# A change to a kernel

A Trainium2 kernel in Tile. Each change is traced through the code before it is run; then its result is given, and at the end why.

## The inputs

From the reference program:

~~~python
D_MODEL = 1024
BATCH = 1
SEQ = 2048
DEPTH = 1
D_INNER = 2 * D_MODEL
M_WIDTH = D_INNER // 2
M_HEADS = 4
M_DV = M_WIDTH // M_HEADS
M_DQK = M_DV // 2
M_QK = M_HEADS * M_DQK
M_CHUNK = 128
GATE_CAP = 15.0
S_WIDTH = D_INNER - M_WIDTH
S_HEADDIM = 64
S_HEADS = S_WIDTH // S_HEADDIM
S_GROUPS = 2
S_STATE = 128
S_CONV = 4
S_CHUNK = 128
S_CONV_CH = S_WIDTH + 2 * S_GROUPS * S_STATE
EPS = 1e-6
IN_SIZES = (M_QK, M_QK, M_WIDTH, M_HEADS, M_HEADS, M_WIDTH, M_WIDTH, S_WIDTH, S_CONV_CH, S_HEADS)
D_IN_PROJ = sum(IN_SIZES)
SPLIT_POINTS = tuple(int(p) for p in np.cumsum(IN_SIZES)[:-1])
kernel_name = "hymba_mlstm_ssd_parallel_heads"
_first_inputs = setup_inputs
~~~

The reference program's inputs, by name, type and shape:

~~~text
x: float32 [1, 2048, 1024]
norm_w: float32 [1, 1024]
w_in: float32 [1, 1024, 6680]
b_igate: float32 [1, 4]
b_fgate: float32 [1, 4]
conv_w: float32 [1, 1536, 4]
conv_b: float32 [1, 1536]
dt_bias: float32 [1, 16]
a_log: float32 [1, 16]
d_skip: float32 [1, 16]
mlstm_norm_w: float32 [1, 1024]
ssd_norm_w: float32 [1, 1024]
w_out: float32 [1, 2048, 1024]
final_norm_w: float32 [1024]
~~~

## The kernel

This version passes the check below. Parts that the changes do not touch are left out, as marked.

~~~python
import math
from contextlib import ExitStack
import concourse.bass as bass
import concourse.tile as tile
from concourse import mybir
from concourse._compat import with_exitstack
from concourse.masks import make_identity
F32 = mybir.dt.float32
F32R = mybir.dt.float32r
BF16 = mybir.dt.bfloat16
AF = mybir.ActivationFunctionType
ALU = mybir.AluOpType
PSUM = bass.MemoryType.PSUM
DRAM = bass.MemoryType.DRAM
P = 128
DM = 1024
KT = DM // P
SEQ = 2048
TB = 512
NTB = SEQ // TB
NCH = TB // P
NBLK = SEQ // P
SUP = 2 * TB
NSUP = SEQ // SUP
MH = 4
DV = 256
SH = 16
SG = 2
HPG = SH // SG
HD = 64
GW = HPG * HD
CAP = 15.0
EPS = 1e-6
OFF_Q, OFF_K, OFF_V, OFF_I, OFF_O, OFF_ZM, OFF_ZS, OFF_X, OFF_DT = (
    0, 512, 1024, 2048, 2056, 3080, 4104, 5128, 6664)
OFF_B = OFF_X + 1024
OFF_C = OFF_B + 256
NG = 24
NEG = -1.0e30
NV = DV + 2
QS = float(P) ** -0.5
LOG1P = [2.0 / (2 * i + 1) for i in range(8)]
PHASES = ["h0", "g0", "h1", "h2", "h3", "g1"]
RNAMES = ["R11", "R21", "T2", "T3", "T1", "R22", "T4"]
USE = ["L11", "L12", "S2", "S3", "S1", "S4", "L22"]
def bc(ap, n):
    return ap.unsqueeze(len(ap.shape)).broadcast_to(list(ap.shape) + [n])
def pair_cols(ph):
    n = int(ph[1])
    if ph[0] == "h":
        return [("oz", 0, OFF_O + n * DV, OFF_ZM + n * DV),
                ("oz", 1, OFF_O + n * DV + P, OFF_ZM + n * DV + P),
                ("raw", 2, OFF_V + n * DV, OFF_V + n * DV + P),
                ("raw", 0, OFF_Q + n * P, OFF_K + n * P)]
    return [("conv", 2, OFF_X + n * GW, OFF_X + n * GW + P),
            ("conv", 4, OFF_X + n * GW + 2 * P, OFF_X + n * GW + 3 * P),
            ("conv", 0, OFF_B + n * P, OFF_C + n * P),
            ("zs", 6, OFF_ZS + n * GW, OFF_ZS + n * GW + P),
            ("zs", 8, OFF_ZS + n * GW + 2 * P, OFF_ZS + n * GW + 3 * P)]
@with_exitstack
def hybrid_layer(ctx, tc, x, norm_w, w_in, b_igate, b_fgate, conv_w, conv_b, dt_bias,
# ... lines 62 to 66 left out
    dram = ctx.enter_context(tc.tile_pool(name="dram", bufs=1, space=DRAM))
    cst = ctx.enter_context(tc.tile_pool(name="cst", bufs=1))
    psp = ctx.enter_context(tc.tile_pool(name="psp", bufs=4, space=PSUM))
    psr = ctx.enter_context(tc.tile_pool(name="psr", bufs=4, space=PSUM))
    sml = ctx.enter_context(tc.tile_pool(name="sml", bufs=1))
    main = ctx.enter_context(tc.tile_pool(name="main", bufs=1))
    def pj_tile():
        return psp.tile([P, TB], F32, tag="pj", name="pj")
    def rc_tile():
        return psr.tile([P, TB], F32, tag="rc", name="rc")
    def mk(shape, tag, bufs, nm, dt=F32):
        small = shape[-1] < 128 and len(shape) < 4 and math.prod(shape[1:]) < 100
        return (sml if small else main).tile(shape, dt, tag=tag, name=nm, bufs=bufs)
    def ot(nm, n=1024):
        return mk([P, SUP + 16], "o", 4, nm)[:, 0:n]
    def wt_(nm):
        return mk([P, 1024], "w", 3, nm)
    def tt_(nm):
        return mk([P, 1024], "t", 1, nm)
    def r2(nm, n=512):
        return mk([P, n], "r2", 7, nm)
    def r1(nm, n=NV):
        return mk([P, 272], "r1", 5, nm)[:, 0:n]
    def r5(nm, n=P):
        return mk([P, n], "r5", 9, nm)
    ident = cst.tile([P, P], F32, name="ident")
    make_identity(nc, ident)
    ones = cst.tile([P, P], F32, name="ones")
    nc.vector.memset(ones, 1.0)
    tri = cst.tile([P, P], F32, name="tri")
    nc.gpsimd.affine_select(out=tri, in_=ones, pattern=[[1, P]], compare_op=ALU.is_ge,
                            fill=0.0, base=0, channel_multiplier=-1)
    maskneg = cst.tile([P, P], F32, name="maskneg")
    nc.vector.tensor_scalar(maskneg, tri, -NEG, NEG, op0=ALU.mult, op1=ALU.add)
    mhalf = cst.tile([P, 1], F32, name="mhalf")
    nc.vector.memset(mhalf, -0.5)
    lns = cst.tile([P, 16], F32, name="lns")[:, 0:1]
    nc.vector.memset(lns, math.log(QS))
    gbias = cst.tile([P, NG], F32, name="gbias")
    abc = cst.tile([P, SH], F32, name="abc")
    dcol = cst.tile([P, SG, HPG // 2], F32, name="dcol")
    cw = cst.tile([P, 12, 4], F32, name="cw")
    cb = cst.tile([P, 12], F32, name="cb")
    nwo = cst.tile([P, 16], F32, name="nwo")
    nwc = cst.tile([P, KT], F32, name="nwc")
    halo = cst.tile([P, 12, 3], F32, name="halo")
    nc.vector.memset(halo, 0.0)
    mcar = cst.tile([MH, 1], F32, name="mcar")
    nc.vector.memset(mcar, 0.0)
    def load_consts():
        nc.sync.dma_start(gbias[:, 0:4], b_igate[0].partition_broadcast(P))
        nc.sync.dma_start(gbias[:, 4:8], b_fgate[0].partition_broadcast(P))
        nc.sync.dma_start(gbias[:, 8:24], dt_bias[0].partition_broadcast(P))
        nc.sync.dma_start(abc, a_log[0].partition_broadcast(P))
        nc.scalar.activation(abc, abc, AF.Exp)
        nc.vector.tensor_scalar_mul(abc, abc, -1.0)
        for i in range(2):
            nc.sync.dma_start(dcol[i * HD:(i + 1) * HD],
                              d_skip[0].rearrange("(g r i) -> i g r", g=SG, i=2)[i].partition_broadcast(HD))
        nc.sync.dma_start(cw, conv_w[0].rearrange("(t p) k -> p t k", p=P))
        nc.sync.dma_start(cb, conv_b[0].rearrange("(t p) -> p t", p=P))
        nc.sync.dma_start(nwo[:, 0:8], mlstm_norm_w[0].rearrange("(t p) -> p t", p=P))
        nc.sync.dma_start(nwo[:, 8:16], ssd_norm_w[0].rearrange("(t p) -> p t", p=P))
        nc.sync.dma_start(nwc, norm_w[0].rearrange("(t p) -> p t", p=P))
        nc.vector.tensor_scalar_mul(cw, cw, 0.5)
        nc.vector.tensor_scalar_mul(cb, cb, 0.5)
        nc.vector.tensor_scalar_mul(nwo[:, 0:8], nwo[:, 0:8], 0.25 * float(DV) ** 0.5)
        nc.vector.tensor_scalar_mul(nwo[:, 8:16], nwo[:, 8:16], 0.5)
    hd = [[dram.tile([P, 6, SUP], F32, name=f"hd{s}_{h}") for h in range(MH)] for s in range(NSUP)]
    gd = [[dram.tile([P, 10, SUP], F32, name=f"gd{s}_{g}") for g in range(SG)] for s in range(NSUP)]
    mixd = [[dram.tile([P, 8, P], F32, name=f"mix{j}_{c}") for c in range(NBLK)] for j in range(2)]
    mrowd = [dram.tile([2, MH, TB], F32, name=f"mrow{b}") for b in range(NTB)]
    arowd = [dram.tile([NCH, SH, P], F32, name=f"arow{b}") for b in range(NTB)]
    sumd = {}
    ymd = [dram.tile([P, DM], F32, name=f"ym{c}") for c in range(NBLK)]
    S = {}
    clock = [0]
    due = []
    hsd = {o: dram.tile([P, 2, 4, TB], F32, name="hs" + o) for o in RNAMES}
    cd = [dram.tile([P, NV], F32, name=f"cd{h}") for h in range(MH)]
    hdd = [dram.tile([P, GW], F32, name=f"hdd{g}") for g in range(SG)]
    wsd = [{o: dram.tile([P, 2, 4, TB], F32, name=f"ws{j}{o}") for o in RNAMES} for j in range(2)]
    S = {}
    clock = [0]
    due = []
    def later(n, fn):
        due.append((clock[0] + n, fn))
    def tick(n=1):
        clock[0] += n
        for t, fn in list(due):
            if t <= clock[0]:
                due.remove((t, fn))
                fn()
    def lview(ops, names, hi, lo):
        for i, o in enumerate(names):
            ops[o] = tuple(t[:, i * 512:(i + 1) * 512].rearrange("p (k c) -> p k c", k=4) for t in (hi, lo))
    def split(nm, src, n, ops, names):
        if n == 1024:
            hi, lo = (mk([P, n], "lw", 6, nm + k, F32R) for k in "hl")
        else:
            hi, lo = (mk([P, n], "lh", 3, nm + k, F32R) for k in "hl")
        nc.scalar.copy(hi, src)
        nc.vector.tensor_sub(lo, src, hi.bitcast(F32))
        lview(ops, names, hi, lo)
    def left_sums(ops, a, b, save=None):
        s = wt_("ls")
        nc.vector.tensor_add(s[:, 0:512], b[:, 0:512], b[:, 512:])
        split("la", a, 1024, ops, ["L11", "L12"])
        nc.vector.tensor_sub(s[:, 512:], s[:, 0:512], a[:, 0:512])
        yield
        split("lb", s, 1024, ops, ["S1", "S2"])
        nc.vector.tensor_sub(a[:, 0:512], a[:, 0:512], b[:, 0:512])
        nc.vector.tensor_sub(a[:, 512:], a[:, 512:], s[:, 512:])
        if save is not None:
            nc.sync.dma_start(save[:, 0, :], s)
        split("lc", b[:, 512:], 512, ops, ["L22"])
        yield
        split("ld", a, 1024, ops, ["S3", "S4"])
        if save is not None:
            nc.sync.dma_start(save[:, 1, :], a)
        yield
    def left_w(ops, s, ca, cb_):
        def wcols(c, r0=0):
            return w_in[r0:, c:c + P].rearrange("(k p) c -> p k c", p=P)
        a = wt_("wa")
        nc.sync.dma_start(a.rearrange("p (k c) -> p k c", k=8), wcols(ca))
        if s == 0:
            b = wt_("wb")
            nc.sync.dma_start(b.rearrange("p (k c) -> p k c", k=8), wcols(cb_))
            yield
            d = sumd[ca] = dram.tile([P, 2, 1024], F32, name=f"sum{ca}")
            yield from left_sums(ops, a, b, d)
            return
        s12 = wt_("s12")
        nc.sync.dma_start(s12, sumd[ca][:, 0, :])
        s34 = wt_("s34")
        nc.sync.dma_start(s34, sumd[ca][:, 1, :])
        yield
        split("la", a, 1024, ops, ["L11", "L12"])
        yield
        split("lb", s12, 1024, ops, ["S1", "S2"])
        l22 = r2("l22")
        nc.sync.dma_start(l22.rearrange("p (k c) -> p k c", k=4), wcols(cb_, 512))
        yield
        split("ld", s34, 1024, ops, ["S3", "S4"])
        split("lc", l22, 512, ops, ["L22"])
        yield
    def left_mix(ops, j, c):
        t = [wt_("mx0"), wt_("mx1")]
        for i in range(2):
            nc.sync.dma_start(t[i].rearrange("p (k c) -> p k c", k=8), mixd[j][c + i])
        yield
        yield from left_sums(ops, *t)
    def product(ps, L, R, start):
        lh, ll = L
        rh, rl = R
        for k in range(4):
            for n, (l, r) in enumerate(((lh, rh), (lh, rl), (ll, rh))):
                nc.tensor.matmul(ps, lhsT=l[:, k, :], rhs=r[:, k, :], start=start and k + n == 0,
                                 stop=k == 3 and n == 2, skip_group_check=True)
    def strassen(L, R, oa, ob, copy):
        pa = pj_tile()
        product(pa, L["L11"], R["R11"], True)
        nc.scalar.copy(oa[0], pa)
        yield
        ps = pj_tile()
        product(ps, L["L12"], R["R21"], True)
        nc.vector.tensor_add(oa[0], ps, oa[0])
        yield
        product(pa, L["S2"], R["T2"], False)
        nc.scalar.copy(ob[0], pa)
        yield
        pd = pj_tile()
        product(pd, L["S3"], R["T3"], True)
        yield
        product(pa, L["S1"], R["T1"], False)
        nc.scalar.copy(ob[1], pa)
        nc.vector.tensor_add(ob[1], pd, ob[1])
        yield
        product(pa, L["S4"], R["R22"], False)
        copy(oa[1], pa)
        yield
        product(pd, L["L22"], R["T4"], False)
        nc.vector.tensor_add(ob[0], pd, ob[0])
    def halves(t, o=0):
        return t[:, o:o + TB], t[:, o + TB:o + SUP]
    def evac_copy(dst, ps):
        nc.scalar.copy(dst, ps)
    def pair(L, R, s, ph, kind, j):
        n = int(ph[1])
        if kind == "conv":
            a, b = ot("ca", SUP + 3), ot("cbt", SUP + 3)
            yield from strassen(L, R, halves(a, 3), halves(b, 3), evac_copy)
            for i, raw in enumerate((a, b)):
                t = (8 + 2 * i + n) if j == 0 else n * 4 + j - 2 + i
                nc.scalar.copy(raw[:, 0:3], halo[:, t, :])
                nc.scalar.copy(halo[:, t, :], raw[:, SUP:SUP + 3])
                dst = tt_("cd")
                nc.scalar.activation(dst, raw[:, 0:SUP], AF.Identity, scale=cw[:, t, 0:1],
                                     bias=cb[:, t:t + 1])
                for q in range(1, 4):
                    nc.vector.scalar_tensor_tensor(dst, raw[:, q:q + SUP], cw[:, t, q:q + 1], dst,
                                                   op0=ALU.mult, op1=ALU.add)
                nc.scalar.activation(raw[:, 0:SUP], dst, AF.Tanh)
                nc.vector.scalar_tensor_tensor(raw[:, 0:SUP], raw[:, 0:SUP], 1.0, dst, op0=ALU.add, op1=ALU.mult)
                nc.sync.dma_start(gd[s][n][:, j + i, :], raw[:, 0:SUP])
            yield
            return
        a, b = ot("oa"), ot("ob")
        if kind == "oz":
            def first(dst, ps):
                nc.scalar.activation(dst, ps, AF.Tanh, scale=0.5)
            yield from strassen(L, R, halves(a), halves(b), first)
            nc.scalar.activation(a[:, 0:TB], a[:, 0:TB], AF.Tanh, scale=0.5)
            t = tt_("tz")
            nc.scalar.activation(t, b, AF.Tanh, scale=0.5)
            nc.vector.scalar_tensor_tensor(b, a, 1.0, b, op0=ALU.add, op1=ALU.mult)
            nc.vector.scalar_tensor_tensor(b, t, 1.0, b, op0=ALU.add, op1=ALU.mult)
            nc.sync.dma_start(hd[s][n][:, 4 + j, :], b)
        elif kind == "raw":
            yield from strassen(L, R, halves(a), halves(b), evac_copy)
            nc.sync.dma_start(hd[s][n][:, j, :], a)
            nc.sync.dma_start(hd[s][n][:, j + 1, :], b)
        else:
            yield from strassen(L, R, halves(a), halves(b), evac_copy)
            for i, z in enumerate((a, b)):
                t = tt_("tz")
                nc.scalar.activation(t, z, AF.Tanh, scale=0.5)
                nc.vector.scalar_tensor_tensor(z, t, 1.0, z, op0=ALU.add, op1=ALU.mult)
                nc.sync.dma_start(gd[s][n][:, j + i, :], z)
        yield
    def out_pair(L, R, j, c):
        a, b = ot("oa"), ot("ob")
        yield from strassen(L, R, halves(a), halves(b), evac_copy)
        for i, t in enumerate((a, b)):
            ct = c + i
            xt = tt_("xr")
            nc.sync.dma_start(xt, x[ct * P:(ct + 1) * P, :] if j == 0 else ymd[ct])
            if j == 0:
                nc.gpsimd.tensor_add(t, t, xt)
                nc.sync.dma_start(ymd[ct], t)
                continue
            (nc.gpsimd if i == 0 else nc.vector).tensor_add(t, t, xt)
            sq = mk([P, 1], "fsq", 2, "fsq")
            nc.scalar.activation(xt, t, AF.Square, accum_out=sq)
            nc.gpsimd.tensor_scalar(sq, sq, 1.0 / DM, EPS, op0=ALU.mult, op1=ALU.add)
            nc.gpsimd.tensor_tensor(sq, sq, mhalf, op=ALU.pow)
            nc.vector.scalar_tensor_tensor(t, t, sq, S["fw"], op0=ALU.mult, op1=ALU.mult)
            nc.sync.dma_start(out[ct * P:(ct + 1) * P, :], t)
        yield
    def right_tile(o):
        return tuple(mk([P, 4, TB], o + k, 1, o + k, F32R) for k in "hl")
    def refill(o, d):
        rt = right_tile(o)
        for i in range(2):
            nc.sync.dma_start(rt[i].bitcast(F32), d[o][:, i])
        return rt
    def halves_out(src, dst):
        t = mk([P, 2, 512], "t", 1, "hl", F32R)
        nc.scalar.copy(t[:, 0, :], src)
        nc.vector.tensor_sub(t[:, 1, :], src, t[:, 0, :].bitcast(F32))
        dst(t.bitcast(F32))
    def tok_norm(r0, nwb, t):
        nc.sync.dma_start(t, x[r0:r0 + P, :])
        ss = mk([P, 1], "ss", 4, "ss")
        jk = mk([P, DM], "r2", 7, "jk", BF16)
        nc.scalar.activation(jk, t, AF.Square, accum_out=ss)
        nc.gpsimd.tensor_scalar(ss, ss, 1.0 / DM, EPS, op0=ALU.mult, op1=ALU.add)
        nc.gpsimd.tensor_tensor(ss, ss, mhalf, op=ALU.pow)
        if nwb is not None:
            nc.vector.scalar_tensor_tensor(t, t, ss, nwb, op0=ALU.mult, op1=ALU.mult)
        else:
            nc.scalar.activation(t, t, AF.Copy, scale=ss)
    def tok_turn(t):
        q = []
        for kh in range(2):
            ps = rc_tile()
            for k in range(4):
                nc.tensor.transpose(ps[:, k * P:(k + 1) * P], t[:, (kh * 4 + k) * P:(kh * 4 + k + 1) * P], ident)
            q.append(ps)
        return q
    def start_h():
        R = {o: right_tile(o) for o in RNAMES}
        nwb = wt_("nwb")
        nc.sync.dma_start(nwb, norm_w[0].partition_broadcast(P))
        xs = []
        def put(o, c, src):
            hi, lo = (t[:, :, c * P:(c + 1) * P] for t in R[o])
            v = src.rearrange("p (k c) -> p k c", k=4)
            nc.scalar.copy(hi, v)
            nc.vector.tensor_sub(lo, v, hi.bitcast(F32))
        for c in range(NCH):
            xs.append(ot("xs"))
            tok_norm(c * P, nwb, xs[c])
            q = tok_turn(xs[c])
            put("R11", c, q[0])
            put("R21", c, q[1])
        yield R
        for c in range(NCH):
            xt = tt_("xt") if c % 2 == 0 else mk([P, HPG, P], "e4", 1, "xt").rearrange("p a b -> p (a b)")
            tok_norm(TB + c * P, nwb, xt)
            q2 = tok_turn(xt)
            q1 = tok_turn(xs[c])
            t12, t1, t2 = r2("t12"), r2("t1"), r2("t2")
            nc.scalar.copy(t12, q2[0])
            nc.vector.tensor_sub(t1, t12, q1[0])
            nc.vector.tensor_sub(t2, q2[1], t1)
            put("T2", c, t2)
            nc.vector.tensor_sub(t12, q2[1], t12)
            put("T3", c, t12)
            put("T1", c, t1)
            put("R22", c, q2[1])
            nc.vector.tensor_sub(t2, q1[1], t2)
            put("T4", c, t2)
        yield R
    def sums_out(q, dst):
        def put(o, t):
            halves_out(t, lambda v: dst(o, v))
        put("R11", q[0, 0])
        yield
        nc.vector.tensor_sub(q[0, 0], q[0, 1], q[0, 0])
        put("T1", q[0, 0])
        yield
        nc.vector.tensor_sub(q[0, 1], q[1, 1], q[0, 1])
        put("T3", q[0, 1])
        yield
        nc.vector.tensor_sub(q[0, 0], q[1, 1], q[0, 0])
        put("T2", q[0, 0])
        yield
        put("R22", q[1, 1])
        yield
        put("R21", q[1, 0])
        yield
        nc.vector.tensor_sub(q[1, 0], q[1, 0], q[0, 0])
        put("T4", q[1, 0])
        yield
    def next_h():
        for c in range(NCH):
            d = slice(c * P, (c + 1) * P)
            e = mk([P, HPG, P], "e4", 1, "qe").rearrange("p a b -> p (a b)")
            q = {(0, 0): e[:, 0:TB], (1, 0): e[:, TB:]}
            for i in range(2):
                if i:
                    for kh in range(2):
                        q[kh, 1] = mk([P, 6, P], "g3", 2, "qg").rearrange("p a b -> p (a b)")[:, 0:TB]
                xt = tt_("xt")
                tok_norm(SUP + i * TB + c * P, None, xt)
                for _ in range(4):
                    yield
                ps = tok_turn(xt)
                for kh in range(2):
                    for k in range(4):
                        m = slice(k * P, (k + 1) * P)
                        nc.scalar.activation(q[kh, i][:, m], ps[kh][:, m], AF.Copy,
                                             scale=nwc[:, kh * 4 + k:kh * 4 + k + 1])
            yield
            def dst(o, v):
                for i in range(2):
                    nc.sync.dma_start(hsd[o][:, i, :, d], v[:, i, :].rearrange("p (k c) -> p k c", k=4))
            yield from sums_out(q, dst)
    def next_w():
        for j in range(2):
            for k in range(4):
                e = mk([P, HPG, P], "e4", 1, "we").rearrange("p a b -> p (a b)")
                q = {(0, 0): e[:, 0:TB], (1, 0): e[:, TB:]}
                for b in range(2):
                    q[b, 1] = mk([P, 6, P], "g3", 2, "wg").rearrange("p a b -> p (a b)")[:, 0:TB]
                for a in range(2):
                    r = j * 8 + a * 4 + k
                    for b in range(2):
                        u = q[a, b]
                        nc.sync.dma_start(u, w_out[r * P:(r + 1) * P, b * TB:(b + 1) * TB])
                        nc.scalar.activation(u, u, AF.Copy, scale=nwo[:, r:r + 1])
                yield
                def dst(o, v):
                    nc.sync.dma_start(wsd[j][o][:, :, k, :], v)
                yield from sums_out(q, dst)
    def gates_mm(s, R):
        wg = r2("wg", 4 * 4 * NG)
        wv = wg.rearrange("p (o k c) -> p o k c", o=4, k=4)
        for o in range(2):
            for c0, w, o0 in ((OFF_I, 8, 0), (OFF_DT, SH, 8)):
                nc.sync.dma_start(wv[:, o, :, o0:o0 + w],
                                  w_in[o * 512:(o + 1) * 512, c0:c0 + w].rearrange("(k p) c -> p k c", p=P))
        nc.vector.tensor_add(wv[:, 2], wv[:, 0], wv[:, 1])
        nc.vector.tensor_scalar_mul(wv[:, 3], wv[:, 0], -1.0)
        wh = mk([P, 1024], "t", 1, "wgs", F32R) if s else mk([P, 6, P], "g3", 2, "wgs", F32R).rearrange("p a b -> p (a b)")
        hi, lo = wh[:, 0:16 * NG], wh[:, 16 * NG:32 * NG]
        nc.scalar.copy(hi, wg)
        nc.vector.tensor_sub(lo, wg, hi.bitcast(F32))
        hv, lv = (t.rearrange("p (o k c) -> p o k c", o=4, k=4) for t in (hi, lo))
        for i, jobs in enumerate((((0, "R11"), (1, "R21")), ((2, "R22"), (3, "T3")))):
            ps = rc_tile()
            for n, (o, r) in enumerate(jobs):
                rh, rl = R[r]
                for k in range(4):
                    p = ps[0:NG, :]
                    nc.tensor.matmul(p, lhsT=hv[:, o, k, :], rhs=rh[:, k, :], start=n == 0 and k == 0, stop=False)
                    nc.tensor.matmul(p, lhsT=hv[:, o, k, :], rhs=rl[:, k, :], start=False, stop=False)
                    nc.tensor.matmul(p, lhsT=lv[:, o, k, :], rhs=rh[:, k, :], start=False, stop=n == 1 and k == 3)
            g = r2("graw") if s else mk([P, 6, P], "g3", 2, "graw").rearrange("p a b -> p (a b)")[:, 0:TB]
            nc.scalar.copy(g[0:NG, :], ps[0:NG, :])
            S["graw", 2 * s + i] = g
            yield
    def gates(b):
        def gt(nm):
            return r5(nm, NCH * 20)
        g24 = S.pop(("graw", b))
        ps = rc_tile()
        for c in range(NCH):
            nc.tensor.transpose(ps[:, c * NG:(c + 1) * NG], g24[0:NG, c * P:(c + 1) * P], ident[0:NG, 0:NG])
        graw = r5("graw2", NCH * NG)
        gv = graw.rearrange("p (c n) -> p c n", n=NG)
        nc.vector.tensor_tensor(gv, ps[:, 0:NCH * NG].rearrange("p (c n) -> p c n", n=NG),
                                gbias.unsqueeze(1).broadcast_to([P, NCH, NG]), op=ALU.add)
        yf, th, e, z = gt("y"), gt("th"), gt("ge"), gt("gz")
        li = mk([P, NCH, MH], "li", 2, "li")
        y = yf.rearrange("p (c n) -> p c n", n=20)
        thv = th[:, 0:NCH * 8].rearrange("p (c n) -> p c n", n=8)
        nc.scalar.activation(thv, gv[:, :, 0:8], AF.Tanh, scale=1.0 / CAP)
        nc.vector.tensor_scalar_mul(li, thv[:, :, 0:4], CAP)
# ... lines 488 to 499 left out
        nc.vector.scalar_tensor_tensor(pl, pl, LOG1P[0], z, op0=ALU.add, op1=ALU.mult)
        sp = mk([P, NCH, 20], "sp", 4, "sp")
        nc.vector.scalar_tensor_tensor(sp.rearrange("p c n -> p (c n)"), yf, 0.0, pl,
                                       op0=ALU.max, op1=ALU.add)
# ... lines 504 to 506 left out
        nc.vector.tensor_mul(cs[:, :, 4:20], sp[:, :, 4:20],
                             abc.unsqueeze(1).broadcast_to([P, NCH, SH]))
        yield
        ps = rc_tile()
        n = NCH * 20
        nc.tensor.matmul(ps[:, 0:n], lhsT=tri, rhs=csf, start=True, stop=True)
        nc.tensor.matmul(ps[:, 128:128 + n], lhsT=ones, rhs=csf, start=True, stop=True)
        cum = mk([P, NCH, 20], "cum", 4, "cum")
        nc.vector.tensor_copy(cum.rearrange("p c n -> p (c n)"), ps[:, 0:n])
        totf = gt("tot")
# ... lines 517 to 519 left out
        ps = rc_tile()
        for c in range(NCH):
            nc.tensor.transpose(ps[0:SH, c * P:(c + 1) * P], cum[:, c, 4:20], ident)
        aT = r2("aT")[0:SH, :]
        nc.vector.tensor_copy(aT, ps[0:SH, :])
        nc.sync.dma_start(arowd[b].rearrange("c h l -> h c l"), aT.rearrange("h (c l) -> h c l", l=P))
        rows = []
        for src in (lambda c: cs[:, c, 0:4], lambda c: li[:, c, :], lambda c: cum[:, c, 0:4]):
            ps = rc_tile()
            for c in range(NCH):
                nc.tensor.transpose(ps[0:MH, c * P:(c + 1) * P], src(c), ident)
            t = r2("grow")[0:MH, :]
            nc.vector.tensor_copy(t, ps[0:MH, :])
            rows.append(t)
        yield
        lfT, liT, bT = rows
        mp = mk([MH, NCH], "mp", 1, "mp")
        nc.vector.tensor_copy(mp[:, 0:1], mcar)
        nc.vector.tensor_tensor_scan(lfT, lfT, liT, mcar, op0=ALU.add, op1=ALU.max)
# ... lines 539 to 563 left out
    def rec_head(s, h):
        seq = [(2 * s + i, c) for i in range(2) for c in range(NCH)]
        L = {}
        def load(n):
            b, c = seq[n]
            o = (b % 2) * TB + c * P
            t = r2("hin").rearrange("p (a l) -> p a l", a=4)
            nc.sync.dma_start(t, hd[s][h][:, 0:4, o:o + P])
            nmi = r1("nmi", 2 * P).rearrange("p (a l) -> p a l", a=2)
            nc.sync.dma_start(nmi, mrowd[b][:, h, c * P:(c + 1) * P].partition_broadcast(P))
            L["in", n] = (t, nmi)
        def scores(n):
            b, c = seq[n]
            G = S["g", b]
            t, nmi = L["in", n]
            E = r5("E")
# ... lines 580 to 599 left out
        def memory(n):
            b, c = seq[n]
            G = S["g", b]
            st, kw, vt, qp = L.pop(("s", n))
            t, nmi = L.pop(("in", n))
            C = S.get("C")
# ... lines 606 to 611 left out
            if C is None:
                C = S["C"] = mk([P, NV + 14], "C", 1, "C")[:, 0:NV]
# ... lines 614 to 631 left out
        def turn(n):
            b, c = seq[n]
            mx, g = L.pop(("m", n))
            ps = rc_tile()
            for i in range(2):
                nc.tensor.transpose(ps[:, i * P:(i + 1) * P], mx[:, i * P:(i + 1) * P], ident)
            nc.vector.tensor_mul(g, ps[:, 0:2 * P].rearrange("p (a l) -> p a l", a=2), g)
            nc.sync.dma_start(mixd[0][b * NCH + c][:, 2 * h:2 * h + 2, :], g)
        load(0)
        S["C"] = None
        if s:
            C = S["C"] = mk([P, NV + 14], "C", 1, "C")[:, 0:NV]
# ... lines 644 to 658 left out
    def rec_group(s, g):
        seq = [(2 * s + i, c) for i in range(2) for c in range(NCH)]
        hs = slice(g * HPG, (g + 1) * HPG)
        ws = slice(4 + g * HPG, 4 + (g + 1) * HPG)
        v3 = "p (r e) -> p r e"
        L = {}
        def load(n):
            b, c = seq[n]
            o = (b % 2) * TB + c * P
            t = mk([P, 6, P], "g3", 2, "gin")
            nc.sync.dma_start(t, gd[s][g][:, 0:6, o:o + P])
            L["in", n] = t
        def decay(n):
            b, c = seq[n]
            G = S["g", b]
            E = mk([P, HPG, P], "e4", 1, "E")
# ... lines 675 to 684 left out
        def tokens(n):
            b, c = seq[n]
            G = S["g", b]
# ... lines 688 to 704 left out
            E = L["E", n][0]
            nc.vector.tensor_mul(E, E, cbm.unsqueeze(1).broadcast_to([P, HPG, P]))
            L["a", n] = (bt, xdt, xw)
        def states(n):
            b, c = seq[n]
            G = S["g", b]
# ... lines 711 to 713 left out
            H = S.get("H")
# ... lines 715 to 729 left out
            if H is None:
                H = S["H"] = mk([P, GW], "H", 1, "H")
                nc.vector.tensor_copy(H, sps)
            else:
                nc.gpsimd.tensor_tensor(H.rearrange(v3, e=HD), H.rearrange(v3, e=HD),
                                        bc(G["cdec"][:, c, hs], HD), op=ALU.mult)
                nc.vector.tensor_add(H, H, sps)
            L["y", n] = y
        def outs(n):
# ... lines 739 to 742 left out
            yps = rc_tile()
            for r in range(HPG):
                o = (r % 2) * HD
                nc.tensor.matmul(yps[o:o + HD, (r // 2) * P:(r // 2 + 1) * P],
                                 lhsT=xdt[:, r * HD:(r + 1) * HD], rhs=E[:, r, :],
                                 start=True, stop=True, tile_position=(0, o))
            z = r2("z").rearrange("p (a l) -> p a l", a=4)
            o = (b % 2) * TB + c * P
            nc.sync.dma_start(z, gd[s][g][:, 6:10, o:o + P])
            nc.vector.tensor_add(y, yps.rearrange("p (a l) -> p a l", l=P), y)
# ... lines 753 to 758 left out
        def norm(n):
            q, y = L.pop(("q", n))
            ps = rc_tile()
            nc.tensor.matmul(ps[:, 0:1], lhsT=q, rhs=ones[:, 0:1], start=True, stop=True)
            r = mk([P, 1], "rn", 3, "r")
            nc.vector.tensor_scalar(r, ps[:, 0:1], 0.25 / GW, EPS, op0=ALU.mult, op1=ALU.add)
            nc.gpsimd.tensor_tensor(r, r, mhalf, op=ALU.pow)
            dg = r5("dg")
            nc.scalar.activation(dg, ident, AF.Copy, scale=r)
            L["r", n] = (dg, y)
        def spread(n):
            b, c = seq[n]
            dg, y = L.pop(("r", n))
            ps = rc_tile()
            nc.tensor.matmul(ps[:, 0:P], lhsT=ones, rhs=dg, start=True, stop=True)
            nc.vector.tensor_tensor(y, ps[:, 0:P].unsqueeze(1).broadcast_to([P, 4, P]), y, op=ALU.mult)
            nc.sync.dma_start(mixd[1][b * NCH + c][:, 4 * g:4 * g + 4, :], y)
        load(0)
        decay(0)
        S["H"] = None
        if s:
            H = S["H"] = mk([P, GW], "H", 1, "H")
            nc.sync.dma_start(H, hdd[g])
        yield
        tokens(0)
        load(1)
        yield
        for n in range(len(seq)):
            states(n)
            if s == 0 and n + 1 == len(seq):
                nc.sync.dma_start(hdd[g], S["H"])
            yield
            outs(n)
            later(3, lambda n=n: norm(n))
            later(5, lambda n=n: spread(n))
            if n + 1 < len(seq):
                decay(n + 1)
                yield
                tokens(n + 1)
                if n + 2 < len(seq):
                    load(n + 2)
            yield
    def rec(s, ph):
        return rec_head(s, int(ph[1])) if ph[0] == "h" else rec_group(s, int(ph[1]))
    NREC = {"h": 10, "g": 25}
    class Weave:
        def __init__(self):
            self.g, self.n, self.done, self.i, self.total = None, 0, 0, 0, 1
        def set(self, g, n, total):
            self.finish()
            self.g, self.n, self.done, self.i, self.total = g, n, 0, 0, total
        def to(self):
            self.i += 1
            i = max(0, self.i - 3)
            while self.g is not None and self.done < self.n and self.done * (self.total - 3) < i * self.n:
                next(self.g, None)
                self.done += 1
        def finish(self):
            if self.g is not None:
                for _ in self.g:
                    pass
            self.g = None
    wv = Weave()
    load_consts()
    jobs = [dict(s=s, ph=ph, pc=pc) for s in range(NSUP) for ph in PHASES for pc in pair_cols(ph)]
    jobs += [dict(j=j, c=c) for j in range(2) for c in range(0, NBLK, 2)]
    for n, jb in enumerate(jobs):
        jb["stage"] = jb["s"] if "s" in jb else 2 + jb["j"]
        jb["L"] = {}
        last = n + 1 == len(jobs)
        jb["new"] = n == 0 or jobs[n - 1]["stage"] != jb["stage"]
        if "s" in jb:
            jb["left"] = left_w(jb["L"], jb["s"], *jb["pc"][2:])
        else:
            jb["left"] = left_mix(jb["L"], jb["j"], jb["c"])
    refs = [None, hsd, wsd[0], wsd[1]]
    Rs = [dict() for _ in refs]
    def begin(n):
        if n >= len(jobs):
            return
        jb = jobs[n]
        R = Rs[jb["stage"]]
        if "s" in jb:
            kind, j = jb["pc"][0:2]
            jb["gen"] = pair(jb["L"], R, jb["s"], jb["ph"], kind, j)
        else:
            jb["gen"] = out_pair(jb["L"], R, jb["j"], jb["c"])
    def left(n):
        if n < len(jobs):
            next(jobs[n]["left"], None)
    first = start_h()
    left(0)
    Rs[0].update(next(first))
    left(0)
    left(0)
    left(0)
    begin(0)
    next(jobs[0]["gen"])
    left(1)
    bg = []
    plan = {}
    def step(n, o):
        jb = jobs[n]
        if n + 1 < len(jobs) and jobs[n + 1]["new"]:
            st = jobs[n + 1]["stage"]
            Rs[st][o] = refill(o, refs[st])
        tick()
        for t in [k for k in plan if k <= clock[0]]:
            for g in plan.pop(t):
                next(g, None)
        wv.to()
    def at(off, g):
        plan.setdefault(clock[0] + off, []).append(g)
    for n, jb in enumerate(jobs):
        g = jb["gen"]
        if jb["new"] and "s" in jb:
            s = jb["s"]
            gm = gates_mm(s, Rs[s])
            next(gm)
            at(3 if s else 6, gm)
            S["gq", s] = [gates(2 * s), gates(2 * s + 1)]
            for off in (2, 7, 9, 11, 13):
                at(off, S["gq", s][0])
            for off in (15, 19, 21, 23, 25):
                at(off, S["gq", s][1])
        if n == 0:
            next(g)
            step(n, "R21")
            Rs[0].update(next(first))
        else:
            next(g)
            step(n, "R21")
        next(g)
        left(n + 1)
        step(n, "T2")
        next(g)
        step(n, "T3")
        next(g)
        left(n + 1)
        step(n, "T1")
        if n + 1 < len(jobs):
            begin(n + 1)
            next(jobs[n + 1]["gen"])
            left(n + 2)
            step(n + 1, "R11")
        next(g)
        left(n + 1)
        step(n, "R22")
        next(g)
        step(n, "T4")
        next(g, None)
        if "s" in jb and (n + 1 == len(jobs) or jobs[n + 1].get("ph") != jb["ph"]):
            nxt = [k for k in jobs[n + 1:] if k.get("ph") == jobs[n + 1].get("ph") and k["stage"] == jobs[n + 1]["stage"]]
            wv.set(rec(jb["s"], jb["ph"]), NREC[jb["ph"][0]], 7 * len(nxt))
            if jb["ph"] == "h1":
                bgq = next_w() if jb["s"] else next_h()
                total = 64 if jb["s"] else 68
                for i in range(total):
                    at(3 + i * 82 // total, bgq)
        if jb["stage"] == 2 and n + 1 < len(jobs) and jobs[n + 1]["stage"] == 3:
            wv.finish()
            for k in range(8):
                tick()
            fw = mk([P, HPG, P], "e4", 1, "fw").rearrange("p a b -> p (a b)")
            nc.sync.dma_start(fw, final_norm_w.partition_broadcast(P))
            S["fw"] = fw
_INS = ['x', 'norm_w', 'w_in', 'b_igate', 'b_fgate', 'conv_w', 'conv_b', 'dt_bias', 'a_log',
        'd_skip', 'mlstm_norm_w', 'ssd_norm_w', 'w_out', 'final_norm_w']
def kernel(**inputs):
# ... lines 928 to 932 left out
    for name in _INS:
        a = np.ascontiguousarray(inputs[name])
        arrays[f"in_{name}"] = a
        args.append(nc.dram_tensor(f"in_{name}", a.shape, mybir.dt.from_np(a.dtype),
                                   kind="ExternalInput").ap())
    args.append(nc.dram_tensor("out_0", (1, SEQ, DM), F32, kind="ExternalOutput").ap())
    with tile.TileContext(nc) as tc:
        hybrid_layer(tc, *args)
    r = run_bass_kernel_spmd(nc, [arrays], core_ids=[0])
    return r.results[0]["out_0"]
~~~

## The check

Each version is built for the chip and then run in the instruction-level simulator with its race detector on. The run must end, and the outputs must be finite and agree with the reference within bounds. A version can fail by a data race, a semaphore race, a deadlock, NaN or inf, wrong values, a read of memory that it has not written, or a refusal by the build. The simulator fills memory that was never written with NaN and refuses most reads of bytes that still belong to an earlier tile. Tile gives a tile its slot at its first write; tiles of one tag take their slots in the order in which the code first writes them, while other ready work may be reordered; a deadlock over slots is found when the kernel is built.

## Change 1, to the kernel above

~~~diff
--- before.py
+++ after.py
@@ -157,37 +157,41 @@
             if t <= clock[0]:
                 due.remove((t, fn))
                 fn()
-    def lview(ops, names, hi, lo):
-        for i, o in enumerate(names):
-            ops[o] = tuple(t[:, i * 512:(i + 1) * 512].rearrange("p (k c) -> p k c", k=4) for t in (hi, lo))
-    def split(nm, src, n, ops, names):
-        if n == 1024:
-            hi, lo = (mk([P, n], "lw", 6, nm + k, F32R) for k in "hl")
-        else:
-            hi, lo = (mk([P, n], "lh", 3, nm + k, F32R) for k in "hl")
-        nc.scalar.copy(hi, src)
-        nc.vector.tensor_sub(lo, src, hi.bitcast(F32))
-        lview(ops, names, hi, lo)
+    def split(ops, o, src):
+        hi, lo = (mk([P, 4, P], "lr", 10, o + k, F32R) for k in "hl")
+        v = src.rearrange("p (k c) -> p k c", k=4)
+        nc.scalar.copy(hi, v)
+        nc.vector.tensor_sub(lo, v, hi.bitcast(F32))
+        ops[o] = (hi, lo)
     def left_sums(ops, a, b, save=None):
-        s = wt_("ls")
-        nc.vector.tensor_add(s[:, 0:512], b[:, 0:512], b[:, 512:])
-        split("la", a, 1024, ops, ["L11", "L12"])
-        nc.vector.tensor_sub(s[:, 512:], s[:, 0:512], a[:, 0:512])
-        yield
-        split("lb", s, 1024, ops, ["S1", "S2"])
-        nc.vector.tensor_sub(a[:, 0:512], a[:, 0:512], b[:, 0:512])
-        nc.vector.tensor_sub(a[:, 512:], a[:, 512:], s[:, 512:])
+        lo, up = slice(0, 512), slice(512, 1024)
+        split(ops, "L11", a[:, lo])
+        yield
+        split(ops, "L12", a[:, up])
+        yield
+        s = mk([P, 1024], "ws", 1, "ls")
+        nc.vector.tensor_add(s[:, lo], b[:, lo], b[:, up])
+        nc.vector.tensor_sub(s[:, up], s[:, lo], a[:, lo])
+        split(ops, "S2", s[:, up])
+        yield
+        nc.vector.tensor_sub(a[:, lo], a[:, lo], b[:, lo])
+        split(ops, "S3", a[:, lo])
+        yield
+        split(ops, "S1", s[:, lo])
         if save is not None:
             nc.sync.dma_start(save[:, 0, :], s)
-        split("lc", b[:, 512:], 512, ops, ["L22"])
-        yield
-        split("ld", a, 1024, ops, ["S3", "S4"])
+        yield
+        nc.vector.tensor_sub(a[:, up], a[:, up], s[:, up])
+        split(ops, "S4", a[:, up])
         if save is not None:
             nc.sync.dma_start(save[:, 1, :], a)
+        yield
+        split(ops, "L22", b[:, up])
         yield
     def left_w(ops, s, ca, cb_):
         def wcols(c, r0=0):
             return w_in[r0:, c:c + P].rearrange("(k p) c -> p k c", p=P)
+        lo, up = slice(0, 512), slice(512, 1024)
         a = wt_("wa")
         nc.sync.dma_start(a.rearrange("p (k c) -> p k c", k=8), wcols(ca))
         if s == 0:
@@ -199,17 +203,24 @@
             return
         s12 = wt_("s12")
         nc.sync.dma_start(s12, sumd[ca][:, 0, :])
-        s34 = wt_("s34")
+        yield
+        split(ops, "L11", a[:, lo])
+        yield
+        s34 = mk([P, 1024], "ws", 1, "s34")
         nc.sync.dma_start(s34, sumd[ca][:, 1, :])
-        yield
-        split("la", a, 1024, ops, ["L11", "L12"])
-        yield
-        split("lb", s12, 1024, ops, ["S1", "S2"])
+        split(ops, "L12", a[:, up])
+        yield
+        split(ops, "S2", s12[:, up])
+        yield
+        split(ops, "S3", s34[:, lo])
         l22 = r2("l22")
         nc.sync.dma_start(l22.rearrange("p (k c) -> p k c", k=4), wcols(cb_, 512))
         yield
-        split("ld", s34, 1024, ops, ["S3", "S4"])
-        split("lc", l22, 512, ops, ["L22"])
+        split(ops, "S1", s12[:, lo])
+        yield
+        split(ops, "S4", s34[:, up])
+        yield
+        split(ops, "L22", l22)
         yield
     def left_mix(ops, j, c):
         t = [wt_("mx0"), wt_("mx1")]
@@ -322,12 +333,14 @@
             nc.sync.dma_start(rt[i].bitcast(F32), d[o][:, i])
         return rt
     def halves_out(src, dst):
-        t = mk([P, 2, 512], "t", 1, "hl", F32R)
-        nc.scalar.copy(t[:, 0, :], src)
-        nc.vector.tensor_sub(t[:, 1, :], src, t[:, 0, :].bitcast(F32))
-        dst(t.bitcast(F32))
+        hi, lo = (mk([P, 512], "hq", 3, "hq" + k, F32R) for k in "hl")
+        nc.scalar.copy(hi, src)
+        dst(0, hi.bitcast(F32))
+        nc.vector.tensor_sub(lo, src, hi.bitcast(F32))
+        dst(1, lo.bitcast(F32))
     def tok_norm(r0, nwb, t):
-        nc.sync.dma_start(t, x[r0:r0 + P, :])
+        if r0 is not None:
+            nc.sync.dma_start(t, x[r0:r0 + P, :])
         ss = mk([P, 1], "ss", 4, "ss")
         jk = mk([P, DM], "r2", 7, "jk", BF16)
         nc.scalar.activation(jk, t, AF.Square, accum_out=ss)
@@ -347,25 +360,33 @@
         return q
     def start_h():
         R = {o: right_tile(o) for o in RNAMES}
+        xs = [ot("xs") for _ in range(NCH)]
+        xt = [tt_("xt") if c % 2 == 0 else mk([P, HPG, P], "e4", 1, "xt").rearrange("p a b -> p (a b)")
+              for c in range(2)]
         nwb = wt_("nwb")
-        nc.sync.dma_start(nwb, norm_w[0].partition_broadcast(P))
-        xs = []
+        for c in range(NCH):
+            nc.sync.dma_start(xs[c], x[c * P:(c + 1) * P, :])
+            if c == 0:
+                nc.sync.dma_start(nwb, norm_w[0].partition_broadcast(P))
+        yield R
+        for c in range(2):
+            nc.sync.dma_start(xt[c], x[TB + c * P:TB + (c + 1) * P, :])
         def put(o, c, src):
             hi, lo = (t[:, :, c * P:(c + 1) * P] for t in R[o])
             v = src.rearrange("p (k c) -> p k c", k=4)
             nc.scalar.copy(hi, v)
             nc.vector.tensor_sub(lo, v, hi.bitcast(F32))
         for c in range(NCH):
-            xs.append(ot("xs"))
-            tok_norm(c * P, nwb, xs[c])
+            tok_norm(None, nwb, xs[c])
             q = tok_turn(xs[c])
             put("R11", c, q[0])
             put("R21", c, q[1])
-        yield R
         for c in range(NCH):
-            xt = tt_("xt") if c % 2 == 0 else mk([P, HPG, P], "e4", 1, "xt").rearrange("p a b -> p (a b)")
-            tok_norm(TB + c * P, nwb, xt)
-            q2 = tok_turn(xt)
+            if c >= 2:
+                xt.append(tt_("xt") if c % 2 == 0 else mk([P, HPG, P], "e4", 1, "xt").rearrange("p a b -> p (a b)"))
+                nc.sync.dma_start(xt[c], x[TB + c * P:TB + (c + 1) * P, :])
+            tok_norm(None, nwb, xt[c])
+            q2 = tok_turn(xt[c])
             q1 = tok_turn(xs[c])
             t12, t1, t2 = r2("t12"), r2("t1"), r2("t2")
             nc.scalar.copy(t12, q2[0])
@@ -378,10 +399,10 @@
             put("R22", c, q2[1])
             nc.vector.tensor_sub(t2, q1[1], t2)
             put("T4", c, t2)
-        yield R
+            yield R
     def sums_out(q, dst):
         def put(o, t):
-            halves_out(t, lambda v: dst(o, v))
+            halves_out(t, lambda i, v: dst(o, i, v))
         put("R11", q[0, 0])
         yield
         nc.vector.tensor_sub(q[0, 0], q[0, 1], q[0, 0])
@@ -420,9 +441,8 @@
                         nc.scalar.activation(q[kh, i][:, m], ps[kh][:, m], AF.Copy,
                                              scale=nwc[:, kh * 4 + k:kh * 4 + k + 1])
             yield
-            def dst(o, v):
-                for i in range(2):
-                    nc.sync.dma_start(hsd[o][:, i, :, d], v[:, i, :].rearrange("p (k c) -> p k c", k=4))
+            def dst(o, i, v):
+                nc.sync.dma_start(hsd[o][:, i, :, d], v.rearrange("p (k c) -> p k c", k=4))
             yield from sums_out(q, dst)
     def next_w():
         for j in range(2):
@@ -438,8 +458,8 @@
                         nc.sync.dma_start(u, w_out[r * P:(r + 1) * P, b * TB:(b + 1) * TB])
                         nc.scalar.activation(u, u, AF.Copy, scale=nwo[:, r:r + 1])
                 yield
-                def dst(o, v):
-                    nc.sync.dma_start(wsd[j][o][:, :, k, :], v)
+                def dst(o, i, v):
+                    nc.sync.dma_start(wsd[j][o][:, i, k, :], v)
                 yield from sums_out(q, dst)
     def gates_mm(s, R):
         wg = r2("wg", 4 * 4 * NG)
@@ -819,7 +839,6 @@
                     pass
             self.g = None
     wv = Weave()
-    load_consts()
     jobs = [dict(s=s, ph=ph, pc=pc) for s in range(NSUP) for ph in PHASES for pc in pair_cols(ph)]
     jobs += [dict(j=j, c=c) for j in range(2) for c in range(0, NBLK, 2)]
     for n, jb in enumerate(jobs):
@@ -843,22 +862,21 @@
             jb["gen"] = pair(jb["L"], R, jb["s"], jb["ph"], kind, j)
         else:
             jb["gen"] = out_pair(jb["L"], R, jb["j"], jb["c"])
-    def left(n):
+    SEQ7 = ["R21", "T2", "T3", "T1", None, "R22", "T4"]
+    order = [0]
+    for n in range(len(jobs)):
+        order += [n, n, n, n] + ([n + 1] if n + 1 < len(jobs) else []) + [n, n]
+    ahead = [0]
+    def left():
+        if ahead[0] < len(order):
+            next(jobs[order[ahead[0]]]["left"])
+            ahead[0] += 1
+    def load(n):
         if n < len(jobs):
-            next(jobs[n]["left"], None)
-    first = start_h()
-    left(0)
-    Rs[0].update(next(first))
-    left(0)
-    left(0)
-    left(0)
-    begin(0)
-    next(jobs[0]["gen"])
-    left(1)
-    bg = []
+            next(jobs[n]["left"])
     plan = {}
     def step(n, o):
-        jb = jobs[n]
+        left()
         if n + 1 < len(jobs) and jobs[n + 1]["new"]:
             st = jobs[n + 1]["stage"]
             Rs[st][o] = refill(o, refs[st])
@@ -869,47 +887,59 @@
         wv.to()
     def at(off, g):
         plan.setdefault(clock[0] + off, []).append(g)
+    first = start_h()
+    Rs[0].update(next(first))
+    load(0)
+    gm0 = gates_mm(0, Rs[0])
+    load_consts()
+    next(first)
+    left()
+    left()
+    begin(0)
+    next(jobs[0]["gen"])
+    next(first)
+    left()
+    load(1)
     for n, jb in enumerate(jobs):
         g = jb["gen"]
         if jb["new"] and "s" in jb:
             s = jb["s"]
-            gm = gates_mm(s, Rs[s])
-            next(gm)
+            gm = gates_mm(s, Rs[s]) if s else gm0
+            if s:
+                next(gm)
             at(3 if s else 6, gm)
             S["gq", s] = [gates(2 * s), gates(2 * s + 1)]
             for off in (2, 7, 9, 11, 13):
                 at(off, S["gq", s][0])
             for off in (15, 19, 21, 23, 25):
                 at(off, S["gq", s][1])
+        next(g)
         if n == 0:
-            next(g)
-            step(n, "R21")
-            Rs[0].update(next(first))
-        else:
-            next(g)
-            step(n, "R21")
+            next(first)
+            next(gm0)
+            next(first)
+            left()
+            left()
+        step(n, "R21")
         next(g)
-        left(n + 1)
         step(n, "T2")
         next(g)
         step(n, "T3")
         next(g)
-        left(n + 1)
         step(n, "T1")
         if n + 1 < len(jobs):
             begin(n + 1)
             next(jobs[n + 1]["gen"])
-            left(n + 2)
+            load(n + 2)
             step(n + 1, "R11")
         next(g)
-        left(n + 1)
         step(n, "R22")
         next(g)
         step(n, "T4")
         next(g, None)
         if "s" in jb and (n + 1 == len(jobs) or jobs[n + 1].get("ph") != jb["ph"]):
             nxt = [k for k in jobs[n + 1:] if k.get("ph") == jobs[n + 1].get("ph") and k["stage"] == jobs[n + 1]["stage"]]
-            wv.set(rec(jb["s"], jb["ph"]), NREC[jb["ph"][0]], 7 * len(nxt))
+            wv.set(rec(jb["s"], jb["ph"]), NREC[jb["ph"][0]], 7 * len(nxt) if "s" in jobs[n + 1] else 42)
             if jb["ph"] == "h1":
                 bgq = next_w() if jb["s"] else next_h()
                 total = 64 if jb["s"] else 68
~~~

### Trace

**Step 1. Inventory.**
- `lview` and the wide `split` go. The new `split(ops, o, src)` makes one hi/lo pair of [P,4,P] F32R in tag "lr", 10 slots; tags "lw" (6) and "lh" (3) go.
- `left_sums`: seven yields, order L11, L12, S2, S3, S1, S4, L22; `s` moves from "w" to "ws" (1 slot).
- `left_w`, s=1: same order; `s34` in "ws", `l22` (tag "r2") held longer.
- `halves_out`: two [P,512] tiles in "hq" (3 slots) instead of one "t" tile; `dst` takes `(o, i, v)`.
- `tok_norm` may skip its DMA; `start_h` loads early and yields five times.
- `load_consts` moves; `left()` follows `order`; `load(n)` is separate; `gm0` runs inside n=0.
- The last weave total becomes 42.

**Step 2. Space.** Per partition, removed: lw 6×4096 = 24576 and lh 3×2048 = 6144, together 30720 bytes. Added: lr 10×2048 = 20480, ws 4096, hq 3×2048 = 6144, together 30720. Tag "t" keeps its 4096-byte maximum through `tt_`. None of the new shapes meets `shape[-1] < 128`, so all are in `main`. The total is unchanged.

**Step 3. Are the seven operands still the right values?** Before: S1 = s low, S2 = s high, S3 = a low − b low, S4 = a high − s high. Now L11 and L12 are split from `a` before any change to it. `s[:, up] = s[:, lo] - a[:, lo]` precedes `a[:, lo] - b[:, lo]`. `a[:, up] - s[:, up]` comes after the L12 split. `save[:, 0]` is issued after both halves of `s` are final, and `save[:, 1]` after S3 and S4. At s=1 the halves read, `s12[:, up]` as S2 and `s34[:, lo]` as S3, match that layout. The values agree.

**Step 4. Does any bare `next` run out, or read an operand not yet written?** `order` has 0 at index 0; indices 1–4 are job 0 (L12, S2, S3, S1), 5 is job 1 L11, 6–7 are job 0 S4 and L22, 8–11 are job 1 L12 to S1, 12 is job 2 L11. Each left generator yields once for the load and seven times after, which is the 1 + 7 resumptions it receives.

Prologue: `left()` twice gives indices 0, 1; the L11 product follows; `left()` gives 2. In n=0: the L12 product, then `left()` twice gives 3, 4, and step R21 gives 5 (job 1 was loaded by `load(1)`). T2 gives 6, T3 gives 7, T1 gives 8, then `load(2)`, R11 gives 9, R22 gives 10, T4 gives 11. In n=1, step R21 takes index 12, job 2, already loaded. Each job has seven steps, so this repeats. For the last job, step R21 takes 7N−2 and T2 takes 7N−1; the `len(order)` guard stops the rest. Every product finds its key in `ops`.

**Step 5. Do five pairs in "lr" suffice?** Index 5 needs pair 0 released; its product is in the prologue. Index 12 needs pair 7 (job 0 L22), whose product is at the end of n=0. Products consume in the same order as `order`, including next-job L11 before S4. Each wait points to a release earlier in the code.

**Step 6. "w" and "ws".** Writes into the three "w" slots run nwb, a0, b0, a1, b1, a2. `load(1)` writes a1, which waits for nwb, whose last reader is `tok_norm` for c=3, later in the code. Is this a cycle? That `tok_norm` needs xt[3] in "e4" (after xt[1]), "r2" scratch and "ss"; none needs a1. Other ready work may pass the waiting load, so xt[2] and xt[3] can be loaded. b1 waits for a0, released at index 6. Index 6 stands behind index 5 in "lr", and index 5 needs only a1. At n=1, b2 waits for a1 until index 13, while index 12 needs only a2, whose slot b0 left at index 7. No cycle forms.

In "ws", job 0's `s` is last read at index 6 and by its save; job 1's first write is at index 9, or index 8 in the s=1 form. One slot suffices.

**Step 7. Start-up.** `next(first)` is called five times: prologue three, n=0 two. `start_h` yields once and then once per c: five. R11 and R21 are complete after the second call, before the first product. All of T2, T3, T1, R22, T4 are written by the fifth, ahead of the T2 product. `gm0`'s first part uses R11 and R21; its second, at offset 6, uses R22 and T3. `gates(0)` at clock 2 finds its graw entry because `next(gm0)` precedes step R21. `load_consts` precedes gates and conv, the readers of gbias, abc, cw and cb.

The "o" slots hold xs[0..3]; `oa` of job 0 needs xs[0], turned for the last time at c=0 in the second call, before that copy. "t" goes xt[0], xt[2], then `tz`, each after its predecessor's readers.

**Step 8. `hq`.** `hi` and `lo` are written before their DMAs. `v` of [P,512] matches `wsd[j][o][:, i, k, :]`; its [P,4,128] view matches `hsd[o][:, i, :, d]`. The sub reads `src` before `sums_out` overwrites it, in code order, which Tile's tracking keeps. Operands are SBUF only, starting at partition 0.

**Step 9. `l22` holds an "r2" slot across about four step rounds, formerly about two.** Could it close a cycle among seven slots? Its release is the L22 split (index 14 for such a job), which needs lr pair 9, that is an S2 product emitted earlier. That chain goes through pj, "o" and "t". At s=1 the "t" user `wgs` depends on `wg`, allocated near `l22`, but the `tz` tiles of the s=0 pairs precede `wgs`. A longer hold looks like delay only. The other "r2" users sit partly in left-out lines (decay, outs, rec_head and others), so the exact peak cannot be counted.

**Step 10. Weave 42.** After the last g1 the weave spreads 25 resumptions over 39 counted ticks, sparser than the 25 over 25 used when four jobs follow. `load` for the first j=1 job stays at the old place and reads mixd[1][0] and [1], written by s=0. Blocks 8 to 15 are finished sooner than before, and `finish()` with eight ticks still stands before stage 3.

**Step 11. Weighing.** No fault was found. The riskiest new access is the a1 load in `load(1)`, waiting on nwb; it closes because `tok_norm(None, nwb, xt[c])` for c=3 needs nothing from job 1. The residual risk is a slot deadlock in "r2" from the longer `l22`. The forecast is a pass.

Verdict before the run: it passes the check (chance of passing: 85 in 100).

### Result

The version passed the check. It also gave the right result on a Trainium2 chip.

## Why change 1 passed

A near version deadlocked:

~~~text
DeadlockException: Deadlock detected!
Tile ls_717 (needed by I-718, InstTensorTensor from kernel.py::173) is waiting for a slot of tag 'w' of pool 'main' (bufs=4); all of that tag's slots are held by wa_444, wa_713, wb_446, wb_715.
If the tiles on a line above must be live at the same time, raise bufs= for their tag or give some of them another tag.
  line 969, in kernel: with tile.TileContext(nc) as tc:
~~~

From that version to this one:

~~~diff
--- before.py
+++ after.py
@@ -81,5 +81,5 @@
         return mk([P, SUP + 16], "o", 4, nm)[:, 0:n]
     def wt_(nm):
-        return mk([P, 1024], "w", 4, nm)
+        return mk([P, 1024], "w", 3, nm)
     def tt_(nm):
         return mk([P, 1024], "t", 1, nm)
@@ -170,5 +170,5 @@
         split(ops, "L12", a[:, up])
         yield
-        s = wt_("ls")
+        s = mk([P, 1024], "ws", 1, "ls")
         nc.vector.tensor_add(s[:, lo], b[:, lo], b[:, up])
         nc.vector.tensor_sub(s[:, up], s[:, lo], a[:, lo])
@@ -204,9 +204,9 @@
         s12 = wt_("s12")
         nc.sync.dma_start(s12, sumd[ca][:, 0, :])
-        s34 = wt_("s34")
+        yield
+        split(ops, "L11", a[:, lo])
+        yield
+        s34 = mk([P, 1024], "ws", 1, "s34")
         nc.sync.dma_start(s34, sumd[ca][:, 1, :])
-        yield
-        split(ops, "L11", a[:, lo])
-        yield
         split(ops, "L12", a[:, up])
         yield
~~~

The place most likely to break is the "w" ring, since `load(n + 2)` writes the next job's tiles before the current job has finished with its own. Between jobs 1 and 2, `order` gives indices 8 (L12), 9 (S2, which writes `s`), 12 (job 2 L11) and 13 (S4, last reader of job 1's `a`). `load(2)` stands between 8 and 9.

In the near version `s = wt_("ls")` drew from "w" with 4 slots. The message shows two `wa`/`wb` pairs holding all four while `ls_717` waits for its first write at the `tensor_add`. These are likely jobs 1 and 2: the older pair is released only by work behind that add, the newer only after later splits. That is a cycle.

Here `s = mk([P, 1024], "ws", 1, "ls")` gives the sum its own slot. With 3 slots in "w" of the two tiles of `load(2)` only `b2` waits for a release later in the code, that of `a1`, and index 12 needs only `a2`; nothing before index 13 reads `b2`. Moving `s34` to "ws" after the L11 split also keeps the one-slot ring in job order: written in the load, the first `s34` would precede the `ls` of the last s=0 job.

The deciding rule is in the message: live tiles of one tag need that many slots. The order comes from the code.

The trace in hindsight. Step 6 decided it: it walked "w" through nwb, a0, b0, a1, b1, a2, placed b0's release at index 7 and a1's at index 13, and gave "ws" one slot. The recount agrees, as do the 30720 bytes of step 2, the 7N indices of step 4, and the 39 and 25 of step 10.

Step 9 rested partly on left-out lines, because other "r2" users are not all printed; its doubt about a deadlock from the longer `l22` is settled by the pass. The trace did not say that `ls` kept in "w" would close the cycle, but its slot walk relied on the separate tag.

To carry over. When tiles are loaded a job ahead, list the tiles of each tag live at the point where the current job first writes its scratch. If the prefetch can fill the tag before that write, and their releases depend on it, a separate tag for the scratch removes the cycle.
